# A change to a kernel

A Trainium2 kernel in raw Bass. Each change is traced through the code before it is run; then its result is given, and at the end why.

## The inputs

From the reference program:

~~~python
D_MODEL = 1024
BATCH = 1
SEQ = 512
DEPTH = 1
GRID_W = 64
N_Q_HEADS = 16
N_KV_HEADS = 4
HEAD_DIM = 64
ROPE_THETA = 10000.0
Q_BLOCK = 128
SSD_EXPAND = 2
D_INNER = SSD_EXPAND * D_MODEL
SSD_HEAD_DIM = 64
N_SSD_HEADS = D_INNER // SSD_HEAD_DIM
N_SSD_GROUPS = 4
D_STATE = 128
D_CONV = 5
CHUNK = 128
D_FF = 4 * D_MODEL
EPS = 1e-6
ATTN_Q_DIM = N_Q_HEADS * HEAD_DIM
ATTN_KV_DIM = N_KV_HEADS * HEAD_DIM
CONV_DIM = D_INNER + 2 * N_SSD_GROUPS * D_STATE
D_IN_PROJ = ATTN_Q_DIM + 2 * ATTN_KV_DIM + CONV_DIM + D_INNER + 2 * N_SSD_HEADS + 2 * D_MODEL
DEPTH_2 = 2
N_A = max(1, DEPTH_2 // 2)
N_B = DEPTH_2 - N_A
D_RNN = 1280
RNN_BLOCKS = 10
RNN_BW = D_RNN // RNN_BLOCKS
CONV_WIDTH = 4
LRU_C = 8.0
N_HEADS = 8
QK_NOPE = 128
QK_ROPE = 64
V_DIM = 128
KV_RANK = 256
Q_RANK = 384
ATTN_SCALE = (QK_NOPE + QK_ROPE) ** -0.5
_drawn_inputs = setup_inputs
def setup_inputs(seed=0):
    out = dict(first_inputs(seed))
    for name, value in second_inputs(seed + 1).items():
        if name != "x":
            out[name + "_2"] = value
    return out
def setup_inputs(seed=0):
    import zlib
    import numpy as np
    out = dict(_drawn_inputs(seed))
    spreads = {}
    factors = {'norm1_w': 8.0,
     'norm2_w': 5.822,
     'q_norm_w': 8.0,
     'k_norm_w': 8.0,
     'conv_b': 8.0,
     'ssd_D': 8.0,
     'ssd_norm_w': 8.0,
     'norm_a_2': 4.027,
     'b_rg_2': 8.0,
     'b_ig_2': 8.0,
     'norm_kv_2': 8.0,
     'kv_norm_2': 8.0,
     'norm_b_2': 8.0,
     'q_norm_2': 8.0,
     'final_norm_2': 2.839}
    for name, (base, spread) in spreads.items():
        noise = np.random.default_rng([zlib.crc32(name.encode()), seed]).standard_normal(out[name].shape)
        drawn = base * np.exp(spread * noise) if base else spread * noise
        out[name] = __import__('jax').numpy.asarray(drawn.astype(out[name].dtype))
    for name, factor in factors.items():
        out[name] = (out[name] * factor).astype(out[name].dtype)
    return out
~~~

## The kernel

This version passes the check below. Parts that the changes do not touch are left out, as marked.

~~~python
from contextlib import ExitStack
import concourse.bass as bass
from concourse import mybir
F32 = mybir.dt.float32
F32R = mybir.dt.float32r
BF16 = mybir.dt.bfloat16
ALU = mybir.AluOpType
ACT = mybir.ActivationFunctionType
AX = mybir.AxisListType.X
P = 128
D_MODEL, SEQ = 1024, 512
N_Q, N_KV, HD = 16, 4, 64
# ... lines 13 to 15 left out
N_HEADS, QK_NOPE, QK_ROPE, V_DIM, KV_RANK, Q_RANK = 8, 128, 64, 128, 256, 384
# ... lines 17 to 19 left out
KT = D_MODEL // P
NCH = SEQ // P
PAIRS = D_INNER // P
PPG = PAIRS // N_GROUPS
# ... lines 24 to 27 left out
RT = D_RNN // P
# ... lines 29 to 34 left out
BPS = 4
SLAB = BPS * P
RAW_RING, RING = 4, 7
POOL_TURN = RAW_RING * RING
AHEAD = RING - 1
# ... lines 40 to 43 left out
for _name, _w in _PRM:
# ... lines 45 to 48 left out
QK = [(kind, t) for t in range(QT) for kind in ("k", "q") if kind == "q" or t < KVT]
# ... lines 50 to 69 left out
def rnn_steps():
    steps = []
# ... lines 72 to 80 left out
def plan():
    order, tiles, at = [], {}, 0
# ... lines 83 to 158 left out
    return tiles, order, at // BPS
TILES, ORDER, N_SLABS = plan()
# ... lines 161 to 164 left out
for _name in TILES:
    _early = _name[0] == "ga" and _name[1] < N_EARLY
    _ring = (0, 1, 7) if _name[0] in MIXER or _early and _name[1] not in EARLY_IN_QK.values() else \
        (1,) if _name == ("ga", N_EARLY - 1) else (0, 1) if _name[0] in NARROW or _early else \
        (3, 4, 5, 6) if _name[:2] == ("vh", 0) else (0, 1) if _name in (("kn", 0), ("gh", 0)) else (7,) if _name == ("qn", 0) else \
        (0, 1, 2) if _name[0] in LATENT else (0, 1, 3, 5, 6) if _name[0] == "ob" else (0, 1, 3, 4, 5, 6)
    _b = _ring[_turn % len(_ring)]
    BANK_OF[_name] = (_b, _used[_b])
# ... lines 173 to 176 left out
NORMS = ([("n1", KT), ("ssd", PAIRS)] + [(name, 1) for name in QK] + [("n2", KT), ("na", KT), ("nkv", KT), ("ckv", CKT), ("cq", CQT), ("fin", KT)])
NORM_AT, STAT_AT, _n = {}, {}, 0
for _j, (_name, _w) in enumerate(NORMS):
    NORM_AT[_name], STAT_AT[_name] = _j, (_n, _w)
    _n += _w
TOKEN_NORMS = [name for name, _ in NORMS if name not in QK_AT]
ROOT_AT = {name: j for j, name in enumerate(TOKEN_NORMS)}
POOLED = {"ssd": PAIRS - 1, "n2": KT - 2, "na": KT - 1, "nkv": KT - 1, "fin": KT - 2}
POOL_AT, SUM_AT, SQ_USED, _p, _s = {}, {}, [], 0, 0
# ... lines 186 to 192 stand in the diff
            _s += 1
            SQ_USED.append(("pe", _s))
# ... lines 195 to 201 stand in the diff
LAST_IN_BANK0 = [n for n in TILES if BANK_OF[n][0] == 0 and n in QK_AT or n == ("ga", N_EARLY - 2) and BANK_OF[n][0] == 0][-1]
LAST_TILE = {}
for _name in TILES:
    _, _at, _b = TILES[_name]
    for _s in range(_at // BPS, (_at + _b - 1) // BPS + 1):
        LAST_TILE[_s] = TILES[_name][0]
class Steps:
    def __init__(self, eng, sem):
        self.eng, self.sem, self.n = eng, sem, 0
# ... lines 211 to 213 left out
    def settle(self):
        self.eng.wait_ge(self.sem, self.n)
def build(nc, d):
    with ExitStack() as ctx:
        stack = [ctx]
        def sb(name, shape, dt=F32):
            return stack[-1].enter_context(nc.sbuf_tensor(name, shape, dt))
        def sem(name):
            return ctx.enter_context(nc.semaphore(name))
        class Arena:
            def __enter__(self):
                stack.append(ExitStack())
# ... lines 226 to 231 left out
        xF = sb("x_stream", [P, KT, SEQ])
        aH, aL = sb("a_hi", [P, KT, SEQ], F32R), sb("a_lo", [P, KT, SEQ], F32R)
# ... lines 234 to 240 left out
        sq = [sb(f"sq{i}", [P, SEQ]) for i in range(2)]
        sq_sum = sb("square_sum", [P, SEQ])
        std, rstd, rs_ssd = sb("std", [P, SEQ]), sb("rstd", [P, SEQ]), sb("rstd_ssd", [P, SEQ])
        roots = sb("roots_by_token", [P, NCH * len(TOKEN_NORMS)])
        ident, trif, trib, ones, blk64 = (cst[:, i * P:(i + 1) * P] for i in range(5))
        identb, mask_kq, mask_qk = (cstb[:, i * P:(i + 1) * P] for i in range(3))
        def col(name, i=0, n=1):
            a = PCOL[name][0] + i
            return prm[:, a:a + n]
        modc, gain1, gain2 = small[:, 0:48], small[:, 48:56], small[:, 56:64]
        csl, cth, eps = small[:, 64:72], small[:, 72:80], small[:, 80:81]
        w05, cwh, hbr = small[:, 82:98], small[:, 98:242], small[:, 242:262]
        nsp, lt = small[:, 262:272], small[:, 272:312]
        nsp2 = lt[:, 0:RT]
        mx = [small[:, 312:316], small[:, 316:320]]
# ... lines 256 to 263 stand in the diff
                Dm = sb("M", [P, 4, SEQ])
                XS = [sb(n, [P, NCH, P]) for n in ("X_state_f", "X_state_b", "X_tok")]
                BF = [sb(f"B_feat{b}", [P, SEQ]) for b in range(2)]
                CF = [sb(f"C_feat{b}", [P, SEQ]) for b in range(2)]
# ... lines 268 to 278 left out
            with Arena():
# ... lines 280 to 288 left out
                std_last = sq_sum
            with Arena():
                cH, cL = sb("c_hi", [P, KT, SEQ], F32R), sb("c_lo", [P, KT, SEQ], F32R)
                piece2 = [sb(f"ada2_piece{b}", [P, ADA_W]) for b in range(2)]
                acc2 = [sb(f"ada2_acc{b}", [P, ADA_W]) for b in range(2)]
# ... lines 294 to 304 left out
        with Arena():
            rope2 = (rs_ssd, rstd)
            turned_q = std
# ... lines 308 to 317 left out
            PT2 = sb("probs2", [P, NCH, SEQ])
            ckf = PT2[:, 0:CQT, :]
        bank = [ctx.enter_context(nc.psum_tensor(f"bank{i}", [P, SEQ], F32)) for i in range(8)]
        PST = bank[2]
# ... lines 322 to 340 stand in the diff
        nfull = sem("normed")
        hiA, hiB, hiC, hiY, hiK, hiX = (sem(f"hi_{n}") for n in "ABCYKX")
        rdyA, rdyB, rdyC, rdyY, rdyK, rdyX = (sem(f"ready_{n}") for n in "ABCYKX")
        dt_turned = sem("dt_turned")
# ... lines 345 to 382 left out
        def gb(name):
            return bank[BANK_OF[name][0]]
# ... lines 385 to 388 left out
        def r32(ap):
            return ap.bitcast(F32)
        block = ctx.enter_context(nc.Block())
        @block.sync
        def _(sp):
# ... lines 394 to 405 stand in the diff
            with sp.Fori(RAW_RING, whole, RAW_RING) as s0:
                for b in range(RAW_RING):
                    sp.wait_ge(lo_done, s0 + (b - RAW_RING + 1))
                    sp.dma_start(raw[b][:, :], d["ws"][bass.ds(s0 + b, 1)].rearrange("o p n -> (o p) n"))\
                        .then_inc(w_in[b], 16)
            for s in range(whole, N_SLABS):
                sp.wait_ge(lo_done, s - RAW_RING + 1)
                sp.dma_start(raw[s % RAW_RING][:, :], d["ws"][s]).then_inc(w_in[s % RAW_RING], 16)
            for m in range(KT):
                sp.wait_ge(fin_ready, m + 1)
                sp.dma_start(d["out"][m], xF[:, m, :]).then_inc(s_out, 16)
            sp.wait_ge(s_out, 16 * KT)
        @block.gpsimd
        def _(pool):
            def fill_attention():
                parts = [(vv[:, :, :, HD:HD + 1], 1.0)]
                parts += [(r32(kH[g][HD:HD + 1, :]), 1.0) for g in range(N_KV)]
                for n, (part, value) in enumerate(parts):
                    nc.gpsimd.memset(part, value).then_inc(fills, 1)
                    pool.wait_ge(fills, n + 1)
            def add_square(norm, k):
                n, step = STAT_AT[norm][0] + k, POOL_AT[norm] + k - 1
# ... lines 428 to 435 stand in the diff
                    first = sq_sum
                nc.gpsimd.tensor_tensor(sq_sum[:, :], first[:, :], sq[n % 2][:, :], ALU.add).then_inc(sq_added, 1)
            squares = {}
            for i in range(1, PAIRS - 1):
                squares.setdefault(slab_of((between(i + 1) or [("so", N_GROUPS - 1, 0)])[0]) + (AHEAD + 1 if i + 1 in LATE_ROUND else 4), []).append(("ssd", i))
            for norm, kind in (("n2", "wo"), ("na", "m2"), ("nkv", "oa"), ("fin", "ob")):
                for m in range(1, POOLED[norm]):
                    tile = (kind, FQ - 1, m) if kind == "m2" else (kind, 1, m) if kind == "oa" else (kind, m)
                    squares.setdefault(min((TILES[tile][1] + TILES[tile][2] - 1) // BPS + RING, N_SLABS), []).append((norm, m))
            def add_probs(h):
# ... lines 446 to 448 left out
                nc.gpsimd.tensor_tensor(den_sum[:, P:SEQ], PT2[:, 0, P:SEQ], PT2[:, 1, P:SEQ], ALU.add).then_inc(den_added, 1)
                for c in range(2, NCH):
                    pool.wait_ge(exp2, NCH * h + c + 1)
                    pool.wait_ge(den_added, (NCH - 1) * h + c - 1)
                    nc.gpsimd.tensor_tensor(den_sum[:, c * P:SEQ], den_sum[:, c * P:SEQ], PT2[:, c, c * P:SEQ], ALU.add)\
                        .then_inc(den_added, 1)
            heads = {}
            for h in range(N_HEADS):
                last = ("gh", h + 2) if h + 2 < N_HEADS else ("qn", min(h + 1, N_HEADS - 1))
                at = (TILES[last][1] + TILES[last][2] - 1) // BPS + (1 if h + 2 < N_HEADS else RAW_RING)
                heads.setdefault(min(at, N_SLABS), []).append(h)
            def rotate(name):
                j = QK_AT[name]
                pool.wait_ge(s_rope, 16)
# ... lines 463 to 467 left out
            def mask_exponents(i):
                for dd in range(2):
                    half, sign = Dm[:, 2 * dd:2 * dd + 2, :].rearrange("p r (c l) -> p (r c) l", c=NCH), 1 - 2 * dd
# ... lines 471 to 486 left out
            for s, end in zip(stops, stops[1:]):
# ... lines 488 to 491 left out
                for norm, k in squares.get(s, ()):
                    add_square(norm, k)
                for h in heads.get(s, ()):
# ... lines 495 to 507 left out
            for norm, k in squares.get(N_SLABS, ()):
                add_square(norm, k)
        @block.scalar
        def _(act):
# ... lines 512 to 514 left out
            def hi_upto(s):
                while state["hi"] <= min(s, N_SLABS - 1):
                    n = state["hi"]
                    act.wait_ge(w_in[n % RAW_RING], 16 * (n // RAW_RING + 1))
                    if n >= RING:
                        act.wait_ge(gemm_done, LAST_TILE.get(n - RING, 0) + 1)
                    A(whi[n % RING][:, :], raw[n % RAW_RING][:, :], ACT.Copy).then_inc(hi_done, 1)
                    state["hi"] += 1
            def tile_in(name):
                hi_upto(slab_of(name) + AHEAD)
                wait_tile(act, name)
            def square(norm, k, src, scale=1.0):
# ... lines 527 to 533 stand in the diff
                A(by_token(norm), PST[:, 0:NCH], ACT.Sqrt, bias=eps, scale=scale).then_inc(std_ready, 1)
            def keep_rows(norm, out):
                act.wait_ge(rows_ready, ROOT_AT[norm] + 1)
                A(out[:, :], PST[:, :], ACT.Copy).then_inc(rows_kept, 1)
# ... lines 538 to 551 stand in the diff
                wait_evac(act, name)
                if q >= 2:
                    act.wait_ge(conv_done, q - 1)
                A(t[2 + q % 2][:, :], t[q % 2][:, :], ACT.Tanh).then_inc(conv_th, 1)
            def gate_early(name):
# ... lines 557 to 564 left out
            inc_evac(A(dtF, gb(("dt",))[0:R2, :], ACT.Copy), ("dt",))
# ... lines 566 to 571 left out
            hi_upto(slab_of(("C", 0)) + AHEAD)
# ... lines 573 to 575 left out
            A(csF, YP[0:R2, :], ACT.Copy).then_inc(cs_sb, 1)
# ... lines 577 to 582 left out
            def load_cs(i):
                src = d["cs"].rearrange("(d h) n -> d h n", d=2)[:, 2 * i:2 * i + 2, :]
                act.dma_start(csB[:, :, :].rearrange("p (d h) n -> p d h n", d=2),
                              src.partition_broadcast(P)).then_inc(csb_in, 16)
# ... lines 587 to 590 left out
            def gated_high(i):
                act.wait_ge(yz_ready, i + 1)
                A(bH[:, i % KT, :], t_yz[i % 2], ACT.Copy, scale=w05[:, i:i + 1]).then_inc(hiB, 1)
                square("ssd", i, t_yz[i % 2], 0.5)
            for i in range(PAIRS):
                g = i // PPG
                if i % PPG == 0:
                    act.wait_ge(bt_done, g + 1)
                    A(BT[:, :, :], STB[:, :], ACT.Copy).then_inc(bt_ev, 1)
# ... lines 600 to 615 left out
                A(XS[2][:, :, :], XT[:, :], ACT.Copy).then_inc(x_kept, 1)
# ... lines 617 to 640 left out
            act.dma_start(rope1[:, :, :], d["rope1"]).then_inc(s_rope, 16)
# ... lines 642 to 648 left out
            def qk_root(name):
                act.wait_ge(stat_mm, SUM_AT[name])
# ... lines 651 to 656 left out
                A(out[:, :], PST[:, :], ACT.Sqrt, bias=eps).then_inc(qk_std, 1)
            def max_row(h):
                act.wait_ge(rows_done, h + 1)
                A(qL[h % Q_RING][HD:HD + 1, :], ROW[0:1, :], ACT.Copy, scale=-1.0).then_inc(row_ready, 1)
            for n, name in enumerate(QK):
# ... lines 662 to 667 left out
                if name == ("q", QT - 3):
                    hi_upto(slab_of(("ga", EARLY_IN_QK[name])) + AHEAD)
# ... lines 670 to 673 left out
                if n == KVT:
                    for c in range(NCH):
# ... lines 676 to 678 left out
                        inc_evac(A(vv[:, c, :, 0:HD], gb(("v", c))[:, 0:N_KV * HD].rearrange("p (g d) -> p g d", g=N_KV),
                                   ACT.Copy), ("v", c))
            def round_pair(u):
                act.wait_ge(turned, u + 1)
                A(bH[:, u, :], OT[:, :], ACT.Copy).then_inc(hiB, 1)
            qk_root(QK[-1])
            for h in range(N_Q):
                for c in range(NCH):
# ... lines 687 to 690 left out
                    if (h, c) == (0, 2):
                        gate_early(("ga", EARLY_IN_QK[QK[-1]]))
                        hi_upto(slab_of(("gs", 0)) + AHEAD)
                    A(PT[:, c, :], S[n % 2][:, :], ACT.Exp, scale=HD ** -0.5).then_inc(exp_done, 1)
                if h % 2 == 0 and h:
                    round_pair(h // 2 - 1)
                if h + 1 < N_Q:
                    max_row(h + 1)
# ... lines 699 to 705 stand in the diff
            ada2_load(KT)
            ada2_load(KT + 1)
            for m in range(KT):
                if m >= 2:
                    act.wait_ge(mrg, m - 1)
# ... lines 711 to 715 left out
                hi_upto(slab_of(("wa", m)) + AHEAD)
                act.wait_ge(mrg, m + 1)
                A(cH[:, m, :], t[4 + m % 2][:, :], ACT.Copy, scale=0.5).then_inc(hiC, 1)
                hi_upto(slab_of(("gs" if m + 1 < N_EARLY else "ga", m + 1) if m + 1 < KT else ("wo", 0)) + AHEAD)
                for p in (KT + 2 * m + 2, KT + 2 * m + 3):
                    if p < ADA_G * KT:
                        ada2_load(p)
            act.dma_start(xF[:, :, :], d["x"]).then_inc(s_x2, 16)
            for m in range(KT):
                hi_upto(slab_of(("wo", m)) + AHEAD)
                wait_evac(act, ("wo", m))
                square("n2", m, xF[:, m, :])
            root("n2", 1.0 / D_MODEL)
            for k in range(KT):
                act.wait_ge(nfull, KT + k + 1)
                A(aH[:, k, :], t[k % 2][:, :], ACT.Identity, bias=modc[:, 3 * KT + k:3 * KT + k + 1]).then_inc(hiA, 1)
            for f in range(FQ):
# ... lines 733 to 740 left out
                for m in range(KT):
                    hi_upto(slab_of(("m2", f, m)) + AHEAD)
                    if f == FQ - 1:
                        wait_evac(act, ("m2", f, m))
                        A(aH[:, m, :], xF[:, m, :], ACT.Copy, scale=col("na", m)).then_inc(hiA, 1)
# ... lines 746 to 749 left out
            def conv_first(n):
# ... lines 751 to 754 left out
                A(xacc[n % XB][:, :], gb(("xb", n))[:, :], ACT.Identity, scale=col("cw2", 3 * RT + n),
                  bias=col("cb2", n)).then_inc(c20, 1)
            def conv_hi(n):
# ... lines 758 to 760 left out
                A(xH[n % XB][:, :], xacc[n % XB][:, :], ACT.Copy).then_inc(hiX, 1)
            def gates(n):
# ... lines 763 to 771 left out
                inc_evac(A(t[4 + n % 2][:, :], gb(("ig", n))[:, :], ACT.Tanh, scale=0.5,
                           bias=hbr[:, RT + n:RT + n + 1]), ("ig", n))
                wait_evac(act, ("rg", n))
                A(t2[:, n, :], t[2][:, :], ACT.Tanh, scale=nsp[:, n:n + 1], bias=nsp[:, n:n + 1]).then_inc(t2_done, 1)
                if n:
                    act.wait_ge(am1_done, n)
                A(t[3][:, :], t[2][:, :], ACT.Exp, scale=nsp2[:, n:n + 1], bias=nsp2[:, n:n + 1]).then_inc(a_exp, 1)
            def roots(first, count):
# ... lines 780 to 788 left out
                for n in range(first, first + count):
                    A(t2[:, n, :], t2[:, n, :], ACT.Identity, bias=ones[:, 0:1]).then_inc(a_full, 1)
# ... lines 791 to 796 left out
            def gate_hi(n):
                act.wait_ge(y2_ready, n + 1)
                dst, ev = (bH[:, n, :], hiB) if n < KT else (yH[n - KT][:, :], hiY)
                A(dst, yF[:, :], ACT.Copy, scale=0.5).then_inc(ev, 1)
# ... lines 801 to 823 left out
            for m in range(KT):
                hi_upto(slab_of(("oa", 1, m)) + AHEAD)
                wait_evac(act, ("oa", 1, m))
                A(aH[:, m, :], xF[:, m, :], ACT.Copy, scale=col("nkv", m)).then_inc(hiA, 1)
# ... lines 828 to 833 left out
            for k in range(KT):
# ... lines 835 to 838 left out
                A(bH[:, k, :], xF[:, k, :], ACT.Copy, scale=col("nb", k)).then_inc(hiB, 1)
# ... lines 840 to 851 left out
            for i in range(CKT):
                act.wait_ge(ck_x, i + 1)
                A(ckH[:, i, :], t[i % 2][:, :], ACT.Copy).then_inc(hiK, 1)
# ... lines 855 to 868 left out
            def key_hi(h):
                tile_in(("kn", h))
                A(knH[h % 2][:, :], gb(("kn", h))[:, :], ACT.Copy).then_inc(kn_hi, 1)
            def query_hi(h):
                tile_in(("qn", h))
                A(qnH[h % 2][:, :], gb(("qn", h))[:, :], ACT.Copy).then_inc(qn_hi, 1)
            def max_row2(h):
                act.wait_ge(rows2, h + 1)
                A(qrL[h % 2][QK_ROPE:QK_ROPE + 1, :], M[0][0:1, :], ACT.Copy, scale=-1.0).then_inc(row2, 1)
            def round_head(h):
                act.wait_ge(yb, h + 1)
                A(aH[:, h, :], t[2][:, :], ACT.Copy, scale=0.5).then_inc(hiA, 1)
            for i in range(CQT):
                act.wait_ge(ck_x, CKT + i + 1)
                A(cqH[:, i, :], t[i % 2][:, :], ACT.Copy).then_inc(hiK, 1)
# ... lines 884 to 918 left out
        def _(pe):
            mm = nc.tensor.matmul
# ... lines 921 to 926 left out
            def weights(name):
                _, at, blocks = TILES[name]
# ... lines 929 to 958 left out
            def in_a(k):
                return aH[:, k, :]
            def in_a_lo(k):
                return aL[:, k, :]
# ... lines 963 to 966 left out
            def sum_squares(src, first, last):
                for c in range(NCH):
                    ins = mm(PST[:, c:c + 1], src[:, c * P:(c + 1) * P], ones[:, 0:1], start=(first and c == 0),
                             stop=(last and c == NCH - 1))
                return ins
            def stat(norm, k):
                n0, w = STAT_AT[norm]
                pooled = POOLED.get(norm, 0)
                if k < pooled:
                    return
                if pooled and k == pooled:
                    pe.wait_ge(sq_added, POOL_AT[norm] + pooled - 1)
                    sum_squares(sq_sum, True, False)
                pe.wait_ge(sq_ready, n0 + k + 1)
                sum_squares(sq[(n0 + k) % 2], k == 0, k == w - 1).then_inc(stat_mm, 1)
            def qk_stat(name):
                n = STAT_AT[name][0]
                pe.wait_ge(sq_ready, n + 1)
# ... lines 985 to 988 left out
                mm(PST[:, :], blk64, sq[n % 2][:, :], start=True, stop=True).then_inc(stat_mm, 1)
            def rows(norm):
                pe.wait_ge(rstd_ready, ROOT_AT[norm] + 1)
                r = by_token(norm)
                for c in range(NCH):
# ... lines 994 to 1010 stand in the diff
                ins = nc.tensor.transpose(XT[:, c * R2:(c + 1) * R2], dtF[:, c * P:(c + 1) * P], ident[0:R2, 0:R2])
            ins.then_inc(dt_turned, 1)
            feature_tile(("B", 0), in_a, in_a_lo)
            feature_tile(("C", 0), in_a, in_a_lo)
            pe.wait_ge(a_ready, 1)
            for c in range(NCH):
                for dd, tri in ((0, trif), (1, trib)):
                    r = slice(dd * N_SSD, (dd + 1) * N_SSD)
                    mm(STB[:, c * R2 + dd * N_SSD:c * R2 + (dd + 1) * N_SSD], tri, aT[:, c, r], start=True, stop=True)
                    mm(YP[r, c * P:(c + 1) * P], aT[:, c, r], tri, start=True, stop=True)
                ins = mm(STF[:, c * R2:(c + 1) * R2], ones, aT[:, c, :], start=True, stop=True)
# ... lines 1022 to 1026 left out
            def mixer_tile(name, mid=None):
# ... lines 1028 to 1030 left out
                half = name[1] % 2 * PPG
                feature_tile(name, lambda k: bH[:, half + k, :], lambda k: bL[:, half + k, :], (rdyB, PPG * name[1]), mid)
            for i in range(PAIRS):
# ... lines 1034 to 1038 left out
                for c in range(NCH):
                    ins = nc.tensor.transpose(XT[:, c * P:(c + 1) * P], xsF[i % 2][:, c * P:(c + 1) * P], ident)
# ... lines 1041 to 1086 left out
            pe.wait_ge(nfull, KT)
# ... lines 1088 to 1117 left out
            def scores(h, c):
# ... lines 1119 to 1127 left out
                mm(S[n % 2][:, :], kH[g][:, w], qL[b][:, :], start=False, stop=True).then_inc(qk_done, 1)
# ... lines 1129 to 1209 left out
            for kind, n in RNN_STEPS:
# ... lines 1211 to 1213 left out
                elif (kind, n) == ("xb", 0):
                    pe.wait_ge(nfull, 2 * KT)
# ... lines 1216 to 1266 left out
            def scores_for_max2(h, i):
# ... lines 1268 to 1284 left out
                mm(M[i % 2][:, w], identb, mask_qk, start=False, stop=True).then_inc(mxd2, 1)
# ... lines 1286 to 1290 left out
            def scores2(h):
                b = h % 2
                pe.wait_ge(row2, h + 1)
                for c in range(NCH):
# ... lines 1295 to 1302 left out
                    mm(S[n % 2][:, w], identb, mask_kq, start=False, stop=True).then_inc(qk2, 1)
            def values2(h, c):
# ... lines 1305 to 1308 left out
                mm(OP[:, q], vm[:, c, h % VHEADS, :], PT2[:, c, q], start=(c == 0), stop=(c == NCH - 1)).then_inc(pv2, 1)
            def denominator(h):
# ... lines 1311 to 1314 left out
                mm(DEN[:, P:SEQ], ones, den_sum[:, P:SEQ], start=True, stop=True).then_inc(den_done, 1)
# ... lines 1316 to 1347 left out
            tile_pair((("ob", 0), ("ob", 1)), in_a, in_a_lo, lambda k: (rdyA, 4 * KT + k + 1))
            for m in range(2, KT):
                feature_tile(("ob", m), in_a, in_a_lo)
                stat("fin", m - 1)
            stat("fin", KT - 1)
            rows("fin")
        @block.vector
        def _(ve):
            v = Steps(ve, v_step)
            V = nc.vector
            ve.wait_ge(s_in, 64)
            v(V.memset(eps, EPS))
            v(V.tensor_scalar(cwh, prm[:, PCOL["cw"][0]:PCOL["cw"][0] + 6 * 24], 0.5, None, ALU.mult))
            v(V.tensor_scalar(w05, col("ssdn", 0, PAIRS), 0.5, None, ALU.mult))
            V.tensor_scalar(hbr, prm[:, PCOL["brg"][0]:PCOL["brg"][0] + 2 * RT], 0.5, None, ALU.mult).then_inc(vec_prep, 1)
            V.scalar_tensor_tensor(lt[:, 0:RT], col("lam", 0, RT), -1.0, col("lam", 0, RT), ALU.mult, ALU.min)\
                .then_inc(lam_e, 1)
# ... lines 1365 to 1392 stand in the diff
            def wait_rows(norm):
                ve.wait_ge(rows_ready, ROOT_AT[norm] + 1)
            def norm_split(n0, gain, hi, lo, hi_sem, hi0, rdy, shift=None):
                def low(k):
                    ve.wait_ge(hi_sem, hi0 + k + 1)
                    if shift is None:
                        ins = V.tensor_tensor(lo[:, k, :], t[k % 2][:, :], r32(hi[:, k, :]), ALU.subtract)
                    else:
                        ins = V.scalar_tensor_tensor(lo[:, k, :], t[k % 2][:, :], shift(k), r32(hi[:, k, :]), ALU.add,
                                                     ALU.subtract)
                    ins.then_inc(rdy, 1)
                for k in range(KT):
                    if k >= 2:
                        low(k - 2)
                        ve.wait_ge(rdy, hi0 + k - 1)
                    V.scalar_tensor_tensor(t[k % 2][:, :], xF[:, k, :], gain(k), PST[:, :], ALU.mult, ALU.mult)\
                        .then_inc(nfull, 1)
                low(KT - 2)
                low(KT - 1)
                ve.wait_ge(rdy, hi0 + KT)
            def gain_low(norm, k, lo, hi, hi_sem, hi0, rdy):
# ... lines 1414 to 1428 stand in the diff
                v(V.reciprocal(p, p))
                v.settle()
                v(V.scalar_tensor_tensor(z, e, 2.0, p, ALU.mult, ALU.mult))
                v.settle()
                v(V.scalar_tensor_tensor(z2, z, 0.25, z, ALU.mult, ALU.mult))
                v.settle()
                v(V.tensor_scalar(p, z2, 1.0 / (2 * LOG_TERMS + 1), None, ALU.mult))
                v.settle()
                for k in range(LOG_TERMS - 1, 0, -1):
                    v(V.scalar_tensor_tensor(p, p, 1.0 / (2 * k + 1), z2, ALU.add, ALU.mult))
                    v.settle()
                v(V.scalar_tensor_tensor(p, p, 1.0, z, ALU.add, ALU.mult))
                v.settle()
            def conv_taps(name):
                q = CONV_AT[name]
                i = {"xs": name[1], "B": 16 + name[1], "C": 20 + name[1]}[name[0]]
                out, src = t[q % 2], gb(name)
                wait_tile(ve, name)
                v(V.tensor_scalar(out[:, :], src[:, :], cwh[:, 2 * 24 + i:2 * 24 + i + 1],
                                  cwh[:, 5 * 24 + i:5 * 24 + i + 1], ALU.mult, ALU.add))
                v.settle()
                for n, j in enumerate((0, 1, 3, 4)):
                    sh = j - 2
                    o = slice(max(0, -sh), SEQ - max(0, sh))
                    s = slice(max(0, sh), SEQ + min(0, sh))
                    ins = V.scalar_tensor_tensor(out[:, o], src[:, s], cwh[:, j * 24 + i:j * 24 + i + 1], out[:, o],
                                                 ALU.mult, ALU.add)
                    if n < 3:
                        v(ins)
                        v.settle()
# ... lines 1459 to 1473 left out
            bias = tbc[:, None, 0:R2].broadcast_to([P, NCH, R2])
# ... lines 1475 to 1492 left out
            V.tensor_tensor(lnCs[:, :, :], csT[:, :, :], lnT[:, :, :], ALU.add).then_inc(lncs_ready, 1)
            ve.wait_ge(decb, 1)
            V.tensor_tensor(dtw[:, :, :], STF[:, 0:NCH * R2].rearrange("p (c r) -> p c r", c=NCH), csT[:, :, :],
                            ALU.add).then_inc(tot_e, 1)
# ... lines 1497 to 1509 left out
            def gated_low(i):
                ve.wait_ge(hiB, i + 1)
                ve.wait_ge(yz_ready, i + 1)
                V.scalar_tensor_tensor(bL[:, i % KT, :], t_yz[i % 2], w05[:, i:i + 1], r32(bH[:, i % KT, :]), ALU.mult,
                                       ALU.subtract).then_inc(rdyB, 1)
            for i in range(PAIRS):
# ... lines 1516 to 1559 left out
                V.tensor_tensor(Dm[:, 0:2, :], Dm[:, 0:2, :], Dm[:, 2:4, :], ALU.add).then_inc(m_ready, 1)
# ... lines 1561 to 1577 left out
                V.scalar_tensor_tensor(yz, yz, col("ssdD", i), YP[:, :], ALU.mult, ALU.add).then_inc(y_ev, 1)
# ... lines 1579 to 1591 left out
            def qk_inverse(name):
                ve.wait_ge(qk_std, QK_AT[name] + 1)
                V.reciprocal(rstd[:, :], std[:, :]).then_inc(qk_inv, 1)
                ve.wait_ge(qk_inv, QK_AT[name] + 1)
            def half_inverse(name, half):
                ve.wait_ge(qk_std, QK_AT[name] + 1)
                src, w = std_last if name == QK[-1] else std, slice(half * SEQ // 2, (half + 1) * SEQ // 2)
                v(V.reciprocal(rstd[:, w], src[:, w]))
            def turn_k(j):
# ... lines 1601 to 1603 left out
                for hh in range(2):
# ... lines 1605 to 1615 left out
                    V.tensor_tensor(kHL[g][HD:P, :], t[2][0:HD, :], r32(kHL[g][0:HD, :]), ALU.subtract).then_inc(k_ready, 1)
# ... lines 1617 to 1621 left out
            def split_q(h):
# ... lines 1623 to 1629 left out
                V.tensor_tensor(qL[b][0:HD, :], qF[own, u, :], r32(qHH[b][own, :]), ALU.subtract).then_inc(q_ready, 1)
            def share(h):
# ... lines 1632 to 1640 left out
                V.tensor_tensor(out, o[:, :, 0:HD], inv[:, :, None].broadcast_to([P, NCH, HD]), ALU.mult).then_inc(o_ev, 1)
            def split_pair(u):
                ve.wait_ge(hiB, PAIRS + u + 1)
                V.tensor_tensor(bL[:, u, :], OT[:, :], r32(bH[:, u, :]), ALU.subtract).then_inc(rdyB, 1)
# ... lines 1645 to 1685 left out
            for m in range(KT):
# ... lines 1687 to 1701 left out
                V.tensor_tensor(out[:, :], out[:, :], xF[:, m, :], ALU.add).then_inc(mrg, 1)
# ... lines 1703 to 1710 left out
            ve.wait_ge(s_x2, 16)
# ... lines 1712 to 1732 left out
            for f in range(FQ):
                if f == 1:
                    recurrence_rates()
                for m in range(KT):
# ... lines 1737 to 1742 left out
                    V.tensor_tensor(bL[:, m, :], full[:, :], r32(bH[:, m, :]), ALU.subtract).then_inc(rdyB, 1)
# ... lines 1744 to 1751 left out
            ve.wait_ge(rdyA, 3 * KT)
# ... lines 1753 to 1779 left out
            def conv_low(n):
# ... lines 1781 to 1784 left out
                V.tensor_tensor(xL[n % XB][:, :], xacc[n % XB][:, :], r32(xH[n % XB][:, :]), ALU.subtract).then_inc(rdyX, 1)
# ... lines 1786 to 1789 left out
            def decay(n):
                ve.wait_ge(t2_done, n + 1)
                ve.wait_ge(a_exp, n + 1)
                V.scalar_tensor_tensor(t2[:, n, :], t[3][:, :], 1.0, t2[:, n, :], ALU.add, ALU.mult).then_inc(am1_done, 1)
# ... lines 1794 to 1804 left out
            def y_low(n):
# ... lines 1806 to 1812 left out
                V.scalar_tensor_tensor(lo, yF[:, :], 0.5, r32(hi), ALU.mult, ALU.subtract).then_inc(rdy, 1)
# ... lines 1814 to 1866 left out
            def compress(norm, gain, n0, tiles, lo):
                def low(i):
                    ve.wait_ge(hiK, n0 + i + 1)
                    hi = (ckH if lo is ckL else cqH)[:, i, :]
                    V.tensor_tensor(lo[:, i, :], t[i % 2][:, :], r32(hi), ALU.subtract).then_inc(rdyK, 1)
# ... lines 1872 to 1893 left out
            def rope_key():
# ... lines 1895 to 1903 left out
                V.tensor_tensor(krHL[R:P, :], t[0][0:R, :], r32(krHL[0:R, :]), ALU.subtract).then_inc(kr_ready, 1)
# ... lines 1905 to 1929 left out
            def query_rope(h):
# ... lines 1931 to 1938 left out
                V.tensor_tensor(qrL[b][0:R, :], t[0][own, :], r32(qrHH[b][own, :]), ALU.subtract).then_inc(qr_ready, 1)
# ... lines 1940 to 1949 left out
            def split_head(h):
                ve.wait_ge(hiA, 4 * KT + h + 1)
                V.scalar_tensor_tensor(aL[:, h, :], t[2][:, :], 0.5, r32(aH[:, h, :]), ALU.mult, ALU.subtract)\
                    .then_inc(rdyA, 1)
                ve.wait_ge(rdyA, 4 * KT + h + 1)
# ... lines 1955 to 1991 left out
def kernel(x, c, w_ada, b_ada, norm1_w, norm2_w, w_in, q_norm_w, k_norm_w, conv_w, conv_b, A_log, dt_bias, ssd_D,
# ... lines 1993 to 2000 left out
    def arr(a):
        return np.asarray(a, f32)
# ... lines 2003 to 2020 left out
    def matrix(name):
        kind, i = name[0], name[1] if len(name) > 1 else 0
        return {
# ... lines 2024 to 2034 left out
            "qn": lambda: w_uq[:, i, :QK_NOPE], "vh": lambda: w_uv[:, VHEADS * i:VHEADS * (i + 1)].reshape(KV_RANK, VHEADS * V_DIM), "gh": lambda: cols(w_in_b, Q_RANK, i),
            "ob": lambda: cols(w_ob, 0, i)}[kind]()
    stream = np.zeros((P, N_SLABS * SLAB), f32)
    at = 0
    for name, blocks in ORDER:
        if name != "pad":
            w = matrix(name)
            stream[:, at:at + blocks * P] = w.reshape(-1, P, w.shape[1]).transpose(1, 0, 2).reshape(P, -1)
        at += blocks * P
    stream = np.ascontiguousarray(stream.reshape(P, N_SLABS, SLAB).transpose(1, 0, 2))
    def feat(a):
        return arr(a).reshape(-1, P).T
    vectors = {
        "norm1": feat(norm1_w), "norm2": feat(norm2_w), "qn": feat(np.tile(arr(q_norm_w).ravel(), P // HD)),
        "kn": feat(np.tile(arr(k_norm_w).ravel(), P // HD)), "cw": feat(conv_w), "cb": feat(conv_b),
        "ssdD": feat(np.repeat(arr(ssd_D).ravel(), HD)), "ssdn": feat(ssd_norm_w), "na": feat(norm_a_2),
        "cw2": feat(conv_w_2), "cb2": feat(conv_b_2), "brg": feat(b_rg_2), "big": feat(b_ig_2),
        "lam": feat(lru_lambda_2), "nkv": feat(norm_kv_2), "kvn": feat(kv_norm_2), "nb": feat(norm_b_2),
        "qn2": feat(q_norm_2), "fin": feat(final_norm_2), "bada": feat(b_ada), "c": feat(c)}
    prm = np.ascontiguousarray(np.concatenate([vectors[n] for n, _ in _PRM], axis=1))
    r, s = np.arange(P)[:, None], np.arange(P)[None, :]
    blk = (r // HD == s // HD) / HD
    cst = np.concatenate([r == s, r <= s, r >= s, np.ones((P, P)), blk], axis=1).astype(f32)
    cstb = np.concatenate([r == s, np.where(s >= r, 0.0, -1e30), np.where(s <= r, 0.0, -1e30)], axis=1)
    cstb = cstb.astype(ml_dtypes.bfloat16)
    tok = np.arange(SEQ, dtype=f32)
    dim = np.arange(P) % HD
    half = HD // 2
    freq = 10000.0 ** (-2.0 * (dim % half % (half // 2)) / half)
    pos = np.where((dim < half)[:, None], tok[None] // 64, tok[None] % 64)
    ang = (pos.astype(f32) * freq[:, None].astype(f32)).astype(np.float64)
    sign = np.where(dim % half < half // 2, -1.0, 1.0)[:, None]
    rope1 = np.ascontiguousarray(np.stack([np.cos(ang), sign * np.sin(ang)], axis=1).astype(f32))
    dim = np.tile(turn_order, P // QK_ROPE)
    freq = 10000.0 ** (-2.0 * (dim % HR) / QK_ROPE)
# ... lines 2070 to 2080 stand in the diff
         for n, a in inputs.items()}
    d["cs"] = nc.dram_tensor("cs_scratch", (2 * N_SSD, SEQ), F32, kind="Internal").ap()
    d["out"] = nc.dram_tensor("out", (KT, P, SEQ), F32, kind="ExternalOutput").ap()
    build(nc, d)
    res = run_bass_kernel_spmd(nc, [inputs], core_ids=[0])
    out = np.asarray(res.results[0]["out"]).reshape(D_MODEL, SEQ)
    return np.ascontiguousarray(out.T)[None]
~~~

## The check

Each version is built for the chip and then run in the instruction-level simulator with its race detector on. The run must end, and the outputs must be finite and agree with the reference within bounds. A version can fail by a data race, a semaphore race, a deadlock, NaN or inf, wrong values, a read of memory that it has not written, or a refusal by the build. The simulator fills memory that was never written with NaN and refuses most reads of bytes that still belong to an earlier tile. The race detector takes semaphore waits and drains, with what follows from them, as order. Queue order serves between TensorE's matmuls and transposes, except in the row-tile case below; on another engine it does not order a compute instruction's write after an earlier compute instruction's read, whatever the distance. It also counts as data races, when nothing orders them, two engines on one PSUM bank and 32-partition quadrant, reads included; two matmuls from different row tiles of one tiling mode into one bank and quadrant; and two Pool instructions in which different Q7 cores both read or both write the same 16 partitions, the cores being counted from each operand's start partition. A wait on an engine's compute instruction covers its earlier compute instructions. Most reads of SBUF or PSUM bytes last written under another tensor's name are refused, padding included.

## Change 1, to the kernel above

~~~diff
--- before.py
+++ after.py
@@ -186,7 +186,10 @@
 for _name, _w in NORMS:
     POOL_AT[_name] = _p
     for _k in range(_w):
-        if _k < POOLED.get(_name, 0):
+        if _name == "n1":
+            _s += _k == 0
+            SQ_USED.append(("ve", max(_k, 1)))
+        elif _k < POOLED.get(_name, 0):
             _p += _k > 0
             SQ_USED.append(("pool", max(_p, POOL_AT[_name] + 1)))
         else:
@@ -195,7 +198,9 @@
     SUM_AT[_name] = _s
 ADA_W = 2 * D_MODEL
 ADA_G = 3
-ADA_RING = 5
+HALF_W = ADA_W // 2
+ROW_GROUPS = 4
+ROW_W = HALF_W // ROW_GROUPS
 SWAP = [i ^ 16 for i in range(32)]
 def slab_of(name):
     return TILES[name][1] // BPS
@@ -256,8 +261,7 @@
         with Arena():
             ga_early = sb("gates_early", [P, N_EARLY, SEQ])
             with Arena():
-                piece = [sb(f"ada_piece{b}", [P, ADA_W]) for b in range(ADA_RING)]
-                acc = sb("ada_acc", [P, ADA_W])
+                piece = [sb(f"ada_piece{b}", [P, 2, HALF_W]) for b in range(KT)]
             with Arena():
                 csB = sb("cs_rows", [P, 4, SEQ])
                 Ex = sb("C_decayed", [P, 4, SEQ])
@@ -322,19 +326,23 @@
         XT, STF, STB, YP = bank[3:7]
         M, S, OP, DEN = bank[3:5], bank[5:7], bank[7], bank[4]
         ADA = bank[7]
+        MOD_ROWS = bank[3:5]
+        mod_rows = std[:, :].rearrange("p (h n) -> p h n", h=2)
         ROW, OQ, OT = bank[0], (bank[7], bank[1]), bank[2]
         zth = [t[4][:, :], t[5][:, :]]
         t_yz = [xsF[0][:, :], xsF[1][:, :]]
-        s_in, s_x, s_rope, s_x2, s_out = sem("inputs_in"), sem("x_in"), sem("rope_in"), sem("x_again"), sem("out_done")
+        s_in, s_x, s_rope, s_x2, s_out = sem("inputs_in"), [sem(f"x_in{b}") for b in range(2)], sem("rope_in"), sem("x_again"), sem("out_done")
         w_in = [sem(f"slab_in{b}") for b in range(RAW_RING)]
         hi_done, lo_done = sem("slab_hi"), sem("slab_lo")
         gemm_done = sem("tile_done")
         evac = [sem(f"tile_evacuated{b}") for b in range(8)]
         v_step, a_step = sem("vector_step"), sem("scalar_step")
         vec_prep = sem("vector_prep")
-        ada_in, ada2_in = ([sem(f"{n}{b}") for b in range(w)] for n, w in (("ada_in", ADA_RING), ("ada2_in", 2)))
+        ada_in, ada2_in = ([sem(f"{n}{b}") for b in range(w)] for n, w in (("ada_in", KT), ("ada2_in", 2)))
         ada_acc, ada_red, mod_ready = sem("ada_added"), sem("ada_reduced"), sem("mod_ready")
-        c_th = sem("silu_c")
+        c_th, c_ready = sem("silu_c"), sem("silu_c_ready")
+        mod_sum, mod_kept, mod_turned, mod1_ready = (sem(n) for n in ("mod1_rows", "mod1_rows_kept", "mod1_turned", "mod1_ready"))
+        n1_added = sem("n1_squares_added")
         sq_ready, stat_mm, std_ready, rstd_ready = sem("square"), sem("square_summed"), sem("std"), sem("rstd")
         rows_ready, rows_kept, qk_std, qk_inv = sem("rstd_rows"), sem("rstd_rows_kept"), sem("qk_std"), sem("qk_rstd")
         sq_added = sem("squares_added")
@@ -394,12 +402,11 @@
             for n, dst in (("prm", prm), ("cst", cst), ("cstb", cstb), ("tb", tbc)):
                 src = d[n].partition_broadcast(P) if n == "tb" else d[n]
                 sp.dma_start(dst[:, :], src).then_inc(s_in, 16)
+            for half in range(2):
+                k = slice(half * KT // 2, (half + 1) * KT // 2)
+                sp.dma_start(xF[:, k, :], d["x"][:, k, :]).then_inc(s_x[half], 16)
             for p in range(KT):
-                if p >= ADA_RING:
-                    sp.wait_ge(ada_acc, p - ADA_RING + 1)
-                sp.dma_start(piece[p % ADA_RING][:, :], d["ada"][p]).then_inc(ada_in[p % ADA_RING], 16)
-                if p == 2:
-                    sp.dma_start(xF[:, :, :], d["x"]).then_inc(s_x, 16)
+                sp.dma_start(piece[p][:, :, :], d["ada"][p].rearrange("p (k n) -> p k n", k=2)).then_inc(ada_in[p], 16)
             for s in range(RAW_RING):
                 sp.dma_start(raw[s][:, :], d["ws"][s]).then_inc(w_in[s], 16)
             whole = (N_SLABS - RAW_RING + 1) // RAW_RING * RAW_RING
@@ -428,8 +435,7 @@
                 pool.wait_ge(sq_ready, n + 1)
                 if k == 1:
                     at = list(POOLED).index(norm)
-                    if at:
-                        pool.wait_ge(stat_mm, SUM_AT[list(POOLED)[at - 1]])
+                    pool.wait_ge(stat_mm, SUM_AT[list(POOLED)[at - 1] if at else "n1"])
                     first = sq[(n - 1) % 2]
                 else:
                     pool.wait_ge(sq_added, step)
@@ -527,7 +533,7 @@
                 n = STAT_AT[norm][0] + k
                 if n >= 2:
                     who, steps = SQ_USED[n - 2]
-                    act.wait_ge(stat_mm if who == "pe" else sq_added, steps)
+                    act.wait_ge({"pe": stat_mm, "pool": sq_added, "ve": n1_added}[who], steps)
                 A(sq[n % 2][:, :], src, ACT.Square, scale=scale).then_inc(sq_ready, 1)
             def root(norm, scale):
                 act.wait_ge(stat_mm, SUM_AT[norm])
@@ -538,14 +544,24 @@
             act.wait_ge(s_in, 64)
             act.wait_ge(vec_prep, 1)
             A(cth, col("c", 0, KT), ACT.Tanh, scale=0.5).then_inc(c_th, 1)
-            act.wait_ge(s_x, 16)
             for k in range(KT):
+                if k % (KT // 2) == 0:
+                    act.wait_ge(s_x[k // (KT // 2)], 16)
                 square("n1", k, xF[:, k, :])
             root("n1", 1.0 / D_MODEL)
-            hi_upto(AHEAD)
+            def keep_mod_rows(half):
+                act.wait_ge(mod_sum, half + 1)
+                A(mod_rows[:, half, :], MOD_ROWS[half][:, 0:ROW_W], ACT.Copy).then_inc(mod_kept, 1)
+            keep_mod_rows(0)
+            hi_upto(0)
+            keep_mod_rows(1)
+            hi_upto(1)
+            act.wait_ge(mod1_ready, 2)
             for k in range(KT):
                 act.wait_ge(nfull, k + 1)
-                A(aH[:, k, :], t[k % 2][:, :], ACT.Identity, bias=modc[:, k:k + 1]).then_inc(hiA, 1)
+                A(aH[:, k, :], xF[:, k, :], ACT.Identity, bias=modc[:, k:k + 1]).then_inc(hiA, 1)
+                if k in (1, 3):
+                    hi_upto(2 + k // 2)
             def conv_act(name):
                 q = CONV_AT[name]
                 tile_in(name)
@@ -699,7 +715,7 @@
             round_pair(QT - 1)
             def ada2_load(p):
                 if p >= KT + 2:
-                    act.wait_ge(ada_acc, p - 1)
+                    act.wait_ge(ada_acc, p - KT - 1)
                 act.dma_start(piece2[p % 2][:, :], d["ada"][p]).then_inc(ada2_in[p % 2], 16)
             act.wait_ge(pv_done, NCH * N_Q)
             act.wait_ge(rope_done, KVT + QT)
@@ -994,17 +1010,42 @@
                     ins = nc.tensor.transpose(PST[:, c * P:(c + 1) * P], r[:, c:c + 1].broadcast_to([P, P]), ident)
                 ins.then_inc(rows_ready, 1)
             def ada_reduce(src, j):
-                pe.wait_ge(ada_acc, KT * (j + 1))
-                if j:
-                    pe.wait_ge(mod_ready, j)
+                pe.wait_ge(ada_acc, KT * j)
+                if j > 1:
+                    pe.wait_ge(mod_ready, j - 1)
                 for b in range(ADA_W // P):
                     ins = mm(ADA[:, b:b + 1], src[:, b * P:(b + 1) * P], ones[:, 0:1], start=True, stop=True)
                 ins.then_inc(ada_red, 1)
+            def mod_piece(p):
+                half, q = p // (KT // 2), p % (KT // 2)
+                pe.wait_ge(ada_in[p], 16)
+                for kk in range(2):
+                    k = 2 * q + kk
+                    for j in range(ROW_GROUPS):
+                        r = slice(j * P // ROW_GROUPS, (j + 1) * P // ROW_GROUPS)
+                        ins = mm(MOD_ROWS[half][r, 0:ROW_W], csl[:, k:k + 1].broadcast_to([P, P // ROW_GROUPS]),
+                                 piece[p][:, kk, j * ROW_W:(j + 1) * ROW_W], start=(k == 0), stop=(k == KT - 1))
+                if q == KT // 2 - 1:
+                    ins.then_inc(mod_sum, 1)
+            def turn_mod_rows(half):
+                pe.wait_ge(mod_kept, half + 1)
+                for b in range(ROW_W // P):
+                    ins = nc.tensor.transpose(ADA[:, half * ROW_W + b * P:half * ROW_W + (b + 1) * P],
+                                              mod_rows[:, half, b * P:(b + 1) * P], ident)
+                ins.then_inc(mod_turned, 1)
             pe.wait_ge(s_in, 64)
-            for k in range(KT):
-                stat("n1", k)
+            pe.wait_ge(c_ready, 1)
+            mod_piece(0)
+            pe.wait_ge(n1_added, KT - 1)
+            sum_squares(sq_sum, True, True).then_inc(stat_mm, 1)
+            mod_piece(1)
             rows("n1")
-            ada_reduce(acc, 0)
+            mod_piece(2)
+            mod_piece(3)
+            turn_mod_rows(0)
+            for p in range(KT // 2, KT):
+                mod_piece(p)
+            turn_mod_rows(1)
             feature_tile(("dt",), in_a, in_a_lo, (rdyA, 0))
             wait_evac(pe, ("dt",))
             for c in range(NCH):
@@ -1365,28 +1406,24 @@
             ve.wait_ge(c_th, 1)
             v(V.tensor_scalar(csl, cth, 0.5, 0.5, ALU.mult, ALU.add))
             v.settle()
-            v(V.tensor_tensor(csl, csl, col("c", 0, KT), ALU.mult))
-            v.settle()
+            V.tensor_tensor(csl, csl, col("c", 0, KT), ALU.mult).then_inc(c_ready, 1)
+            ve.wait_ge(c_ready, 1)
             def ada_add(p, into):
                 k = p % KT
-                if p < KT:
-                    src = piece[p % ADA_RING]
-                    ve.wait_ge(ada_in[p % ADA_RING], 16 * (p // ADA_RING + 1))
-                else:
-                    src = piece2[p % 2]
-                    ve.wait_ge(ada2_in[p % 2], 16 * ((p - KT) // 2 + 1))
+                src = piece2[p % 2]
+                ve.wait_ge(ada2_in[p % 2], 16 * ((p - KT) // 2 + 1))
                 if k == 0:
                     V.tensor_scalar(into[:, :], src[:, :], csl[:, 0:1], None, ALU.mult).then_inc(ada_acc, 1)
                 else:
-                    ve.wait_ge(ada_acc, p)
+                    ve.wait_ge(ada_acc, p - KT)
                     V.scalar_tensor_tensor(into[:, :], src[:, :], csl[:, k:k + 1], into[:, :], ALU.mult,
                                            ALU.add).then_inc(ada_acc, 1)
             def ada_finish(j):
-                ve.wait_ge(ada_red, j + 1)
+                ve.wait_ge(ada_red, j)
                 w = slice(2 * KT * j, 2 * KT * (j + 1))
                 V.tensor_tensor(modc[:, w], ADA[:, 0:2 * KT], col("bada", 2 * KT * j, 2 * KT), ALU.add)\
                     .then_inc(mod_ready, 1)
-                ve.wait_ge(mod_ready, j + 1)
+                ve.wait_ge(mod_ready, j)
             def inverse(norm):
                 ve.wait_ge(std_ready, ROOT_AT[norm] + 1)
                 V.reciprocal(by_token(norm), by_token(norm)).then_inc(rstd_ready, 1)
@@ -1414,15 +1451,34 @@
                 ve.wait_ge(hi_sem, hi0 + k + 1)
                 V.scalar_tensor_tensor(lo[:, k, :], xF[:, k, :], col(norm, k), r32(hi[:, k, :]), ALU.mult, ALU.subtract)\
                     .then_inc(rdy, 1)
-            for p in range(KT - 1):
-                ada_add(p, acc)
+            for k in range(1, KT):
+                ve.wait_ge(sq_ready, k + 1)
+                if k > 1:
+                    ve.wait_ge(n1_added, k - 1)
+                V.tensor_tensor(sq_sum[:, :], (sq_sum if k > 1 else sq[0])[:, :], sq[k % 2][:, :], ALU.add)\
+                    .then_inc(n1_added, 1)
             inverse("n1")
-            ada_add(KT - 1, acc)
-            ada_finish(0)
+            def first_mod(half):
+                ve.wait_ge(mod_turned, half + 1)
+                w = (1 - half) * KT
+                turned_rows = ADA[:, half * ROW_W:(half + 1) * ROW_W].rearrange("p (b j r) -> p j b r", j=ROW_GROUPS,
+                                                                                  r=P // ROW_GROUPS)[:, :, :, 0]
+                V.tensor_tensor(modc[:, w:w + KT].rearrange("p (j b) -> p j b", j=ROW_GROUPS), turned_rows,
+                                col("bada", w, KT).rearrange("p (j b) -> p j b", j=ROW_GROUPS), ALU.add).then_inc(mod1_ready, 1)
+                ve.wait_ge(mod1_ready, half + 1)
+            first_mod(0)
             v(V.scalar_tensor_tensor(gain1, modc[:, KT:2 * KT], 1.0, col("norm1", 0, KT), ALU.add, ALU.mult))
             v.settle()
             wait_rows("n1")
-            norm_split(0, lambda k: gain1[:, k:k + 1], aH, aL, hiA, 0, rdyA, lambda k: modc[:, k:k + 1])
+            for k in range(KT):
+                V.scalar_tensor_tensor(xF[:, k, :], xF[:, k, :], gain1[:, k:k + 1], PST[:, :], ALU.mult, ALU.mult)\
+                    .then_inc(nfull, 1)
+            first_mod(1)
+            for k in range(KT):
+                ve.wait_ge(nfull, k + 1)
+                ve.wait_ge(hiA, k + 1)
+                V.scalar_tensor_tensor(aL[:, k, :], xF[:, k, :], modc[:, k:k + 1], r32(aH[:, k, :]), ALU.add, ALU.subtract)\
+                    .then_inc(rdyA, 1)
             def log1p(e, z, z2, p):
                 v(V.tensor_scalar(p, e, 2.0, None, ALU.add))
                 v.settle()
@@ -2070,11 +2126,12 @@
     ang = (tok[None] * freq[:, None].astype(f32)).astype(f32).astype(np.float64)
     sign = np.where(dim < HR, 1.0, -1.0)[:, None]
     rope2 = np.ascontiguousarray(np.stack([np.cos(ang), sign * np.sin(ang)]).astype(f32))
+    first_mod = arr(w_ada)[0][:, :ADA_W].reshape(KT // 2, 2, P, 2, HALF_W).transpose(3, 0, 2, 1, 4)[::-1]
+    later_mods = arr(w_ada)[0][:, ADA_W:].reshape(KT, P, ADA_G - 1, ADA_W).transpose(2, 0, 1, 3)
     inputs = {
         "prm": prm, "cst": cst, "cstb": cstb, "ws": stream, "rope1": rope1, "rope2": rope2,
         "tb": np.ascontiguousarray(np.concatenate([arr(dt_bias).ravel(), arr(A_log).ravel()])),
-        "ada": np.ascontiguousarray(arr(w_ada)[0].reshape(KT, P, ADA_G, ADA_W).transpose(2, 0, 1, 3)
-                                    .reshape(ADA_G * KT, P, ADA_W)),
+        "ada": np.ascontiguousarray(np.concatenate([first_mod.reshape(KT, P, ADA_W), later_mods.reshape(-1, P, ADA_W)])),
         "x": np.ascontiguousarray(arr(x)[0].T.reshape(KT, P, SEQ).transpose(1, 0, 2))}
     nc = bacc.Bacc("TRN2", target_bir_lowering=False, num_devices=1, dynamic_dma_scratch_size=1024)
     d = {n: nc.dram_tensor(n, a.shape, BF16 if a.dtype != f32 else F32, kind="ExternalInput").ap()
~~~

### Trace

1. The hunks, in order.
 - SQ_USED/SUM_AT: "n1" squares are now counted on "ve", with one stat_mm step.
 - Constants: ADA_RING goes; HALF_W=1024, ROW_GROUPS=4, ROW_W=256.
 - Arena: eight `piece` tiles [P,2,1024]; `acc` goes.
 - Names: MOD_ROWS = banks 3 and 4, mod_rows = a view of std, s_x in two parts, new semaphores c_ready, mod_sum, mod_kept, mod_turned, mod1_ready, n1_added.
 - SP: x in two halves, then eight unconditional piece loads.
 - Pool: the first pooled norm waits for SUM_AT["n1"].
 - ScalarE: square's wait, keep_mod_rows, hi_upto(0), hi_upto(1), aH taken from xF.
 - ada2_load, ada_reduce, ada_add, ada_finish: counts shifted by KT or by 1.
 - PE: mod_piece, turn_mod_rows into bank 7 (ADA), one sum over sq_sum.
 - VectorE: n1 adds, first_mod, in-place xF scaling, aL.
 - Host: `ada` is laid out anew.

2. Do the square counts agree? SQ_USED[0..7] becomes 1,1,2,3,4,5,6,7 of n1_added. Square n=2 rewrites sq[0] after add 1, which read sq[0] and sq[1]; n=3 waits for 1; n=7 waits for SQ_USED[5]=5, and add 5 read sq[1]. Square n=8 (ssd) waits for 6 and n=9 for 7. Each overwrite follows its reader.

3. The n1 sum: add k waits for sq_ready k+1 and, for k>1, n1_added k-1. PE waits for n1_added 7, then `sum_squares(sq_sum, True, True)` increments stat_mm once. `_s += _k == 0` makes SUM_AT["n1"]=1, which root needs. Pool's first write of sq_sum waits for stat_mm 1, after PE's read and, through it, VectorE's writes. This closes.

4. Is the host layout right? The reshape gives (q, kk, P, half, n), the transpose gives (half, q, P, kk, n), and [::-1] puts columns 1024..2047 first. Piece p=0 holds k=0,1 of the scale half, and mod_piece uses `csl[:, k:k+1]` with k=2q+kk. Piece 3 has k=6,7, and p=4 starts half 1 at k=0. first_mod(0) writes `w=(1-0)*8=8`, the scale columns that gain1 reads. This agrees.

5. The row matmuls: the output is 32 partitions from 32j, 256 columns, stationary width 32, contraction 128. Does `start=(k == 0)` of group j clear another group? The Trainium skill says that the zero region is the bank times the quadrants written, and each j owns one quadrant. All use the full row span, so only column tiles differ, which may share a bank. Piece (half 0, last) has q=3, and its last matmul increments mod_sum to 1. This closes.

6. The turn: `ADA[:, half*256 + b*128 ...]` receives the transpose of mod_rows; column b*128+j*32+r holds row group j. first_mod takes r=0 as "p j b", feature block 2j+b, into "p (j b)". Values match. std is written by ScalarE in both halves before PE reads each under std's name (mod_kept 1, 2).

7. Banks 3 and 4: ScalarE reads bank 3 after mod_sum 1 while PE writes bank 4. No later PE write of bank 3 is printed before turn_mod_rows(0) has waited for mod_kept 1; bank 4 is covered by mod_kept 2. This closes.

8. Bank 7: who reads and who writes it? PE, in order: `turn_mod_rows(0)`, pieces 4 to 7, `turn_mod_rows(1)`. VectorE in `first_mod(0)` waits for `mod_turned` 1 and reads ADA columns 0:256 on all partitions. turn_mod_rows(1) writes ADA columns 256:512 on all partitions. These are disjoint columns of one bank and the same four quadrants. Does anything put the write after the read?

9. PE's waits between the two turns are `pe.wait_ge(ada_in[p], 16)` for p=4..7 and `pe.wait_ge(mod_kept, 2)`. The loads come from SP, which issues them with no wait. mod_kept 2 comes from `keep_mod_rows(1)`, which waits for mod_sum 2, a PE increment.
 Before it ScalarE runs keep_mod_rows(0) and `hi_upto(0)`; with n=0 below RING the latter waits only for w_in[0], again an unconditional load. ScalarE's earlier waits reach VectorE only through vec_prep and n1_added, all before first_mod(0). `act.wait_ge(mod1_ready, 2)` stands after keep_mod_rows(1) and hi_upto(1).
 So mod1_ready 1, the completion of VectorE's read, is waited for by nobody but VectorE before PE's second turn.

10. Could the PE's `rows("n1")` order it? It waits for rstd_ready 1, which VectorE raises before first_mod(0), and PE runs it before turn 0. It does not. The reverse order, read after write, is not enforced either, since first_mod(0) needs only mod_turned 1. The Trainium skill's PSUM page says that two engines on one bank and quadrant collide whether or not the columns are the same. The pair is unordered on every schedule.

11. Rest of the startup: could it deadlock first? PE piece 0 needs c_ready, which needs c_th, with no loop. n1_added 7 needs ScalarE squares, which need x halves. stat_mm, std_ready, rstd_ready and rows_ready follow in turn. VectorE then waits for mod_turned 1, reachable through mod_sum 1 and mod_kept 1; mod_turned 2 does not depend on VectorE's loop. ScalarE's mod1_ready 2 follows. No cycle is seen.

12. xF in place: VectorE's writes follow sq_ready 8, so ScalarE's squares have read it. aH reads follow nfull k+1 and mod1_ready 2; aL follows nfull and hiA k+1. The later reload of x supplies the residual. Printed lines close this.

13. ada2 counts: p=10 waits for ada_acc 1 (formerly 9 with 8 first-stage adds). ada_add(9) waits for 1, ada_reduce(1) for 8, ada_finish(1) for ada_red 1 and mod_ready 1. These agree. Callers are left out.

14. Space: pieces need 8*8192=65536 bytes per partition against 6*8192=49152 before; siblings are partly left out, so no total can be formed. The broadcast stationary reads one fp32 column at step 0 and starts on aligned addresses; no printed rule is broken.

15. The values, counts and layouts follow through. The one fault is bank 7: PE's second set of transposes against VectorE's read of the first set, with no semaphore between. It is met in startup, before any output, and is certain to a detector that works by order. The forecast is a data race on a PSUM bank.

Verdict before the run: it fails with a data race (chance of passing: 5 in 100).

### Result

The version failed with a data race.

~~~text
PsumBankConflict: PSUM bank conflict (core 0): PE WRITE(bank7) and the earlier DVE READ(bank7) both use PSUM bank 7, partitions 0-31, and nothing orders them: the earlier instruction is DVE instruction #16 and engine PE is only synchronized with DVE instructions through #15.
Prior Instruction I-14211 : DVE TensorTensor wait:S[mod1_turned]>=1 out=[dt.float32@small_set+8:[[320, 128], [1, 8]]] in=[dt.float32@bank7_set:[[512, 128], [32, 4], [128, 2]], dt.float32@params_set+319:[[367, 128], [1, 8]]] op=AluOpType.add  update:S[mod1_ready]++1
Current Instruction I-4751 :  PE Matmult wait:S[mod1_rows_kept]>=2 out=[dt.float32@bank7_set+256:[[512, 128], [1, 128]]] in=[dt.float32@consts_set:[[640, 128], [1, 128]], dt.float32@std_set+256:[[512, 128], [1, 128]]] start_tensor_calc=True stop_tensor_calc=True is_transpose=True tile_size=(128, 128) tile_position=(0, 0) 
~~~

## Trying a fix

Steps 8 to 10 found it: DVE TensorTensor I-14211 is `first_mod(0)` reading `bank7`, PE Matmult I-4751 is `turn_mod_rows(1)` writing `bank7_set+256`, waiting only for `mod1_rows_kept` 2. PE needs `mod1_ready` 1, the read's own increment, before that turn.

~~~diff
--- before.py
+++ after.py
@@ -1030,4 +1030,6 @@
             def turn_mod_rows(half):
                 pe.wait_ge(mod_kept, half + 1)
+                if half:
+                    pe.wait_ge(mod1_ready, half)
                 for b in range(ROW_W // P):
                     ins = nc.tensor.transpose(ADA[:, half * ROW_W + b * P:half * ROW_W + (b + 1) * P],
~~~

The second turn now follows the completed DVE read, and `first_mod(1)` already waits for `mod_turned` 2. No cycle arises: `first_mod(0)` needs only `mod_turned` 1, and its increment comes before anything that needs the second turn. No count or space changes. The risk is a later fault that the stop hid, in the enlarged `piece` arena's reuse or in left-out users of `mod_ready`; both seem unlikely. Chance of passing: 88 in 100.

The patched version passed the check.

The run confirms the order: PE's second turn now follows `first_mod(0)`'s read, with no deadlock and right values; the patched version was not run on a chip. The patch cures the fault: the added wait orders the second turn after the read, and no other line differs.

## Why change 1 failed

The rule, from the message and the Trainium skill's PSUM page, is that accesses by two engines to one bank and quadrant must be ordered, disjoint columns included. Before the change `ADA` was filled once for the first group, and `ada_reduce` waited for `mod_ready` j before each later fill.

A run on a chip could go wrong: by that page an overlap raises `PSUM_COLLISION` and colliding reads return wrong data. Whether the two overlap in time on a chip was not tried; pieces 4 to 7 stand between the turns.

The trace in hindsight. The forecast was right, by the true cause, which steps 8 to 10 decided. Step 7 has a false sentence: PE does not write bank 4 while ScalarE reads bank 3, since `turn_mod_rows(0)` holds PE at `mod_kept` 1 before pieces 4 to 7; the step's conclusion stands, on printed lines. Step 9's list of ways from ScalarE to VectorE omits `c_ready` and `rstd_ready`, which come through PE; both precede the read, so its conclusion stands too. Step 12's "Printed lines close this" goes too far: the add that raises `mrg` reads `xF[:, m, :]` before the reload, and no printed line shows what fills it there. Recounted: `SQ_USED` for n1 is 1,1,2,3,4,5,6,7; half 0 lands on `w` = 8; the pieces take 65536 bytes against 49152.

The result leaves steps 11 and 12 open for the failing version, since it stopped at the conflict; the patched version, which keeps those lines and adds one PE wait, ends without deadlock and with right values. Step 13 left the callers, and step 14 the space total, to left-out lines.

To carry over. When one engine fills a PSUM bank in two instalments while another reads the first, look for waits, direct or through other engines, that put that read before or after the second instalment; disjoint columns in the same 32-partition quadrants of the bank do not replace them.
